# A change to a kernel

A Trainium2 kernel in raw Bass. Each change is traced through the code before it is run; then its result is given, and at the end why.

## The inputs

From the reference program:

~~~python
D_MODEL = 1024
BATCH = 1
SEQ = 256
DEPTH = 1
HEAD_DIM = 64
DIL_PAIRS = ((128, 1), (512, 4), (2048, 16))
DIL_HEADS_PER_GROUP = 4
DIL_HEADS = DIL_HEADS_PER_GROUP * len(DIL_PAIRS)
DIL_WIDTH = DIL_HEADS * HEAD_DIM
DIL_OUT_WIDTH = DIL_HEADS_PER_GROUP * HEAD_DIM
SWA_WINDOW = 128
SWA_Q_HEADS = 8
SWA_KV_HEADS = 2
SWA_Q_WIDTH = SWA_Q_HEADS * HEAD_DIM
SWA_KV_WIDTH = SWA_KV_HEADS * HEAD_DIM
ROPE_THETA = 500000.0
ROPE_DIM = HEAD_DIM // 4
D_FF = 4 * D_MODEL
BLOCK = 128
EPS = 1e-6
NEG = -1e30
IN_SIZES = (DIL_WIDTH, DIL_WIDTH, DIL_WIDTH, SWA_Q_WIDTH, SWA_KV_WIDTH, SWA_KV_WIDTH, D_MODEL, D_MODEL)
IN_WIDTH = sum(IN_SIZES)
DEPTH_2 = 2
MIX_WIDTH = D_MODEL
DIFF_WIDTH = MIX_WIDTH // 2
DIFF_HEADS = DIFF_WIDTH // (2 * HEAD_DIM)
SWA_WIDTH = MIX_WIDTH - DIFF_WIDTH
SWA_Q_HEADS_2 = SWA_WIDTH // HEAD_DIM
SWA_GROUP = SWA_Q_HEADS_2 // SWA_KV_HEADS
WINDOW = 128
D_FF_2 = ((8 * D_MODEL // 3 + 127) // 128) * 128
ROPE_THETA_2 = 10000.0
LN_EPS = 1e-5
def setup_inputs(seed=0):
    out = dict(first_inputs(seed))
    for name, value in second_inputs(seed + 1).items():
        if name != "x":
            out[name + "_2"] = value
    return out
def setup_inputs(seed=0):
    import zlib
    import numpy as np
    out = dict(_drawn_inputs(seed))
    spreads = {}
    factors = {'ln1_g': 8.0,
     'q_norm_a': 8.0,
     'k_norm_a': 8.0,
     'q_norm_b': 8.0,
     'k_norm_b': 8.0,
     'sinks': 64.0,
     'ln2_g': 9.488,
     'diff_lambda_2': 2.891,
     'diff_subln_g_2': 8.0,
     'swa_sink_2': 64.0}
    for name, (base, spread) in spreads.items():
        noise = np.random.default_rng([zlib.crc32(name.encode()), seed]).standard_normal(out[name].shape)
        drawn = base * np.exp(spread * noise) if base else spread * noise
        out[name] = __import__('jax').numpy.asarray(drawn.astype(out[name].dtype))
    for name, factor in factors.items():
        out[name] = (out[name] * factor).astype(out[name].dtype)
    return out
~~~

## The kernel

This version passes the check below. Parts that the changes do not touch are left out, as marked.

~~~python
import math
from contextlib import ExitStack
import numpy as np
import concourse.bass as bass
from concourse import mybir
P = 128
TOK = 256
TT = TOK // P
DM = 1024
KD = DM // P
HD = 64
N1 = 5120
DIL_W = 768
DIL_G, DIL_SLOTS = 3, 4
V1, QB1, KB1, VB1, QKV1 = 2 * DIL_W, 3 * DIL_W, 3 * DIL_W + 512, 3 * DIL_W + 640, 3 * DIL_W + 768
OA_W = DIL_SLOTS * HD
# ... lines 17 to 20 left out
LAYERS = 2
KV = 2
ALPHA = (2.0 * LAYERS) ** 0.25
# ... lines 24 to 36 left out
BW = 512
STRIP = (3, 3, 2)
# ... lines 39 to 44 left out
FFN_H = BW // 2
FFN_S = FF2 // FFN_H
PROJ2 = ((0, BW), (DK2, BW), (SQ2, BW), (SK2, 2 * KV * HD), (DV2, BW))
# ... lines 48 to 51 left out
T_LAYER = T_MLP + 2 * MLP_S
L_PROJ = FFN_S
# ... lines 54 to 59 stand in the diff
QK1_BANKS, QK2_BANKS = 9, 7
F32 = mybir.dt.float32
# ... lines 62 to 67 left out
def build(nc, x, positions, ln1_g, w_in, q_norm_a, k_norm_a, q_norm_b, k_norm_b, sinks, w_branch_a,
# ... lines 69 to 82 left out
    x_r = x[0].rearrange("(t p) n -> p t n", p=P)
    out_r = out[0].rearrange("(t p) n -> p t n", p=P)
    ctx = ExitStack()
    with ctx:
        def sb(name, shape, dt=F32):
            return ctx.enter_context(nc.sbuf_tensor(name, shape, dt))
        def sem(name):
            return ctx.enter_context(nc.semaphore(name))
# ... lines 91 to 93 left out
        xres = sb("xres", [P, TT, DM])
        xt_hi = sb("xt_hi", [P, KD, TOK], F32R)
        xt_lo = sb("xt_lo", [P, KD, TOK], F32R)
        ht_hi = sb("ht_hi", [P, BW // P, TOK], F32R)
        ht_lo = sb("ht_lo", [P, BW // P, TOK], F32R)
# ... lines 99 to 105 left out
        ln_b = sb("ln_b", [P, DM])
# ... lines 107 to 125 left out
        stats = sb("stats", [P, TT, 2, 6])
        mv = sb("mv", [P, TT, 2])
        lrs = sb("lrs", [P, TT])
# ... lines 129 to 152 left out
        mixed = proj[:, :, DM:2 * DM]
        mix_b = proj[:, :, 2 * DM:3 * DM]
        ps = ctx.enter_context(nc.psum_tensor("ps", [P, 8, BW], F32))
        loaded = [sem(f"loaded{j}") for j in range(SLOTS)]
        hi_done = [sem(f"hi_done{j}") for j in range(SLOTS)]
        lo_done = [sem(f"lo_done{j}") for j in range(SLOTS)]
        used = [sem(f"used{j}") for j in range(SLOTS)]
        x_loaded = sem("x_loaded")
        const_loaded = sem("const_loaded")
        g_loaded = sem("g_loaded")
        ident_ready = sem("ident_ready")
        mask_pool = sem("mask_pool")
        mask_mod = sem("mask_mod")
# ... lines 166 to 172 left out
        xt_src = sem("xt_src")
        xt_tr = sem("xt_tr")
        xt_hi_done = sem("xt_hi_done")
        xt_lo_done = sem("xt_lo_done")
# ... lines 177 to 194 left out
        hid_act = sem("hid_act")
# ... lines 196 to 202 stand in the diff
        var_ready = sem("var_ready")
# ... lines 204 to 220 left out
        def load(sp, slot, t, dst, src, inc=32):
            if not isinstance(t, int) or t > 0:
                sp.wait_ge(lo_done[slot], t)
            sp.dma_start(dst, src).then_inc(loaded[slot], inc)
# ... lines 225 to 235 left out
        def load_down(sp, t, s):
            k = 0
            for j, n in enumerate((2, 1, 1)):
                load(sp, j, t, raw[j][:, 0:2 * n, :].rearrange("p (k h) n -> p k (h n)", h=2),
                     w_down_r[s, :, k:k + n, :])
# ... lines 241 to 247 stand in the diff
            wi, wo = ffn_in_r[f], ffn_out_r[f]
# ... lines 249 to 256 left out
        def load_strip2(sp, t, l, j, slots):
            col, width = PROJ2[j]
            for q in slots:
                k = sum(STRIP[:q])
                load(sp, q, t, raw[q][:, 0:STRIP[q], 0:width], w_in2_r[l, :, k:k + STRIP[q], col:col + width])
        block = ctx.enter_context(nc.Block())
        @block.sync
        def _(sp):
            for t in range(TT):
                sp.dma_start(xres[:, t, :], x_r[:, t, :]).then_inc(x_loaded, 16)
            sp.dma_start(ln_g[:, :], ln1_g[0, :].partition_broadcast(P)).then_inc(g_loaded, 16)
            load_strip(sp, 0, w_in_r, 0, BW)
            with sp.Fori(1, S1) as s:
                load_strip(sp, s, w_in_r, s * BW, BW)
            load(sp, 0, T_BRANCH, raw[0][:, :, :].rearrange("p (k h) n -> p k (h n)", h=2), wa_r[:, 0:2, :])
            for j in (1, 2):
                load(sp, j, T_BRANCH, raw[j][:, :, :].rearrange("p (k h) n -> p k (h n)", h=2),
# ... lines 274 to 280 stand in the diff
                load_strip(sp, T_MLP - 1 + s * 2, w_up_r, s * BW, BW)
# ... lines 282 to 284 left out
            with sp.Fori(0, LAYERS) as l:
# ... lines 286 to 293 left out
                for s in range(2):
                    load_strip(sp, t + L_WOUT + s, w_out2_r[l], s * BW, BW)
                load_ffn_in(sp, t + L_FFN2, ffn_in_r[1], l, 0)
                load_ffn(sp, t + L_FFN2, 1, l)
# ... lines 298 to 304 stand in the diff
            pool.tensor_scalar(dst, src, scale, eps, ALU.mult, ALU.add)
            pool.drain()
            pool.tensor_tensor(dst, dst, half[:, 0:dst.shape[-1]], ALU.pow).then_inc(done, 1)
        def norm_pool(pool, q, T, n):
            for t in range(TT):
                for b in ((0, 1), range(2, n))[t]:
                    if b == 0:
                        pool.wait_ge(hi_done[1], T + 1)
                    m = pool.tensor_tensor(wlo[1][:, b, :], raw[1][:, b, :], whi[1][:, b, :].bitcast(F32), ALU.subtract)
                if t == 1:
                    m.then_inc(lo_done[1], 1)
                pool.wait_ge(var_ready, 2 * q + t + 1)
                pool.tensor_tensor(lrs[:, t:t + 1], mv[:, t, 1:2], ln_eps[:, :], ALU.add)
                pool.drain()
                pool.tensor_tensor(lrs[:, t:t + 1], lrs[:, t:t + 1], half[:, 0:1], ALU.pow).then_inc(lrs_ready, 1)
        def rms_pool(pool, i):
            for t in range(TT):
                pool.wait_ge(rms_sum, 2 * i + t + 1)
                rsqrt(pool, lrs[:, t:t + 1], mv[:, t, 1:2], 1.0 / DM, EPS1, rms_rstd)
        @block.gpsimd
        def _(pool):
            pool.memset(half[:, :], -0.5)
            pool.memset(ln_eps[:, :], EPS2 / ALPHA ** 2)
            pool.memset(per_head[:, :], 1.0 / (2 * HD))
            pool.memset(ident[:, :], 0.0)
# ... lines 330 to 335 stand in the diff
            for j, g in enumerate((q_norm_a, k_norm_a, q_norm_b, k_norm_b)):
                pool.dma_start(gain[:, j, :], g[0, :].partition_broadcast(P)).then_inc(const_loaded, 16)
            pool.dma_start(sink1[:, :], sinks[0, :].partition_broadcast(P)).then_inc(const_loaded, 16)
# ... lines 339 to 345 stand in the diff
            pool.iota(dist[:, :], [[1, P]], base=P, channel_multiplier=-1).then_inc(consts_set, 1)
            pool.drain()
# ... lines 348 to 354 left out
            pool.drain().then_inc(mask_pool, 1)
# ... lines 356 to 358 left out
            for s in range(S1_GATES, S1):
                pool.wait_ge(proj_out, 2 * s + 2)
                g = gates[:, :, (s - S1_GATES) * BW:(s - S1_GATES + 1) * BW]
                pool.tensor_scalar(g, g, 0.5, 0.5, ALU.mult, ALU.add).then_inc(gate_half, 1)
            rms_pool(pool, 1)
            with pool.Fori(0, LAYERS) as l:
# ... lines 365 to 367 left out
                pool.tensor_tensor(square[:, 0:TT * BW].rearrange("p (t n) -> p t n", t=TT), heads_out[:, :, 0:BW],
                                   heads_out[:, :, 0:BW], ALU.mult).then_inc(dsq, 1)
                pool.wait_ge(dsum_ready, l + 1)
                pool.tensor_tensor(drs[:, :], dss[:, :], per_head[:, :].to_broadcast([P, TT * 4]), ALU.mult)
                pool.drain()
                pool.tensor_scalar(drs[:, :], drs[:, :], 1.0, EPS2, ALU.mult, ALU.add)
                pool.drain()
# ... lines 375 to 377 left out
        def split_hi(act, slot, t, n, width=BW):
            act.wait_ge(loaded[slot], 32 * (t + 1))
            if not isinstance(t, int) or t > 0:
                act.wait_ge(used[slot], t)
            act.activation(whi[slot][:, 0:n, 0:width], raw[slot][:, 0:n, 0:width], ACT.Copy).then_inc(hi_done[slot], 1)
        def split_lo(dve, slot, t, n, width=BW):
            dve.wait_ge(hi_done[slot], t + 1)
            dve.tensor_tensor(wlo[slot][:, 0:n, 0:width], raw[slot][:, 0:n, 0:width],
                              whi[slot][:, 0:n, 0:width].bitcast(F32), ALU.subtract).then_inc(lo_done[slot], 1)
        def split_round(split, eng, t, width=BW, after=(3, 3), after_width=BW):
            split(eng, 2, t, STRIP[2], width)
            split(eng, 0, t + 1, after[0], after_width)
            split(eng, 1, t + 1, after[1], after_width)
        def gate_plan():
            blocks, at = [], 0
# ... lines 393 to 404 left out
        def xt_act(act, n, tiles=KD, toks=range(TT)):
            for t in toks:
                for b in range(2):
                    m = min(4, tiles - 4 * b)
                    act.wait_ge(xt_tr, 4 * n + 2 * t + b + 1)
                    act.activation(xt_hi[:, 4 * b:4 * b + m, t * P:(t + 1) * P],
                                   ps[:, 2 * t + b, 0:m * P].rearrange("p (k n) -> p k n", k=m),
                                   ACT.Copy).then_inc(xt_hi_done, 1)
        def paired(ap, heads):
            return ap.rearrange("p (g r d) -> p r g d", r=KV, d=HD)[:, heads // 4]
        def read_strip(act, done, parts, banks, func=ACT.Copy, scale=1.0):
            act.wait_ge(used[2], done)
            for t in range(TT):
                for col, width, dst in parts:
                    src, d = ps[:, banks[t], col:col + width], dst(t)
                    if len(d.shape) == 3:
                        src = src.rearrange("p (g d) -> p g d", d=HD)
                    m = act.activation(d, src, func, scale=scale)
                m.then_inc(proj_out, 1)
        def read_proj1(act, s):
# ... lines 425 to 427 left out
            if c < QB1 < c + BW:
                parts = [plain(0, QB1 - c), heads(QB1 - c, 0)]
            elif c < KB1 < c + BW:
                parts = [heads(0, 4), plain(KB1 - c, BW)]
            else:
                parts = [plain(0, BW)]
# ... lines 434 to 437 left out
        def read_proj2(act, t, j):
            col, width = PROJ2[j]
            if col == SQ2:
                parts = [(4 * r * HD, 4 * HD, lambda i, r=r: paired(proj[:, i, col:col + width], 4 * r)) for r in range(KV)]
            else:
                parts = [(0, width, lambda i: proj[:, i, col:col + width])]
# ... lines 444 to 492 left out
        def rms_act(act, i, toks=range(TT)):
            for t in toks:
                if i > 0:
                    act.wait_ge(res_ready, t + 1)
                act.activation(normed[:, t, :], xres[:, t, :], ACT.Square,
                               accum_out=mv[:, t, 1:2]).then_inc(rms_sum, 1)
        def hidden_act(act, g, done, par, ffn, tile0=None):
            w = FFN_H if ffn else BW
            for t in range(TT):
# ... lines 502 to 505 left out
                act.activation(hid_a[:, t, 0:w], ps[:, 2 * par + t, 0:w], ACT.Silu if ffn else ACT.Relu).then_inc(hid_act, 1)
# ... lines 507 to 535 left out
        def mlp_split(split, eng, t, s, mid, after):
# ... lines 537 to 539 left out
            split(eng, 1, t + 2 * s, 2)
            split(eng, 2, t + 2 * s, 2)
            split(eng, 0, t + 2 * s + 1, after[0])
# ... lines 543 to 557 stand in the diff
                    act.activation(cosb[:, :, :], part[:, :, :], ACT.Sin).then_inc(trig_ready, 1)
# ... lines 559 to 606 left out
            hidden_act(act, MLP_S - 1, mlp_up(MLP_S - 1) + 1, 1, False)
# ... lines 608 to 626 stand in the diff
                    if i >= 2:
# ... lines 628 to 632 left out
                xt_act(act, n + 2)
                split_hi(act, 0, t + L_WOUT + 1, 3)
                split_hi(act, 1, t + L_WOUT + 1, 3)
# ... lines 636 to 641 stand in the diff
                    m = min(4, tiles - 4 * b)
                    ks, tok = slice(4 * b, 4 * b + m), slice(t * P, (t + 1) * P)
                    dve.wait_ge(xt_hi_done, 4 * n + 2 * t + b + 1)
                    dve.tensor_tensor(xt_lo[:, ks, tok], ps[:, 2 * t + b, 0:m * P].rearrange("p (k n) -> p k n", k=m),
                                      xt_hi[:, ks, tok].bitcast(F32), ALU.subtract).then_inc(xt_lo_done, 1)
        def maxima(dve, first, base, u):
# ... lines 648 to 655 left out
            if u < UNITS // 2:
                if first:
# ... lines 658 to 662 left out
                    dve.drain()
                    dve.tensor_scalar(ntop[:, i, 0:1], top[:, i, 0:1], -1.0, None, ALU.mult).then_inc(top_ready, 1)
                    return
                dve.tensor_reduce(top[:, i, :], s.rearrange("p (r n) -> p r n", r=2)[:, :, 0:TOK], AX.X, ALU.max)
                dve.drain()
                dve.tensor_scalar(ntop[:, i, :], top[:, i, :], -SCALE, None, ALU.mult).then_inc(top_ready, 1)
# ... lines 669 to 674 left out
            dve.drain()
            dve.tensor_tensor(top[:, i, :], top[:, i, :], dsink[:, i, :], ALU.max)
            dve.drain()
# ... lines 678 to 693 left out
        def read_out(dve, first, base, u):
# ... lines 695 to 703 left out
            if u < UNITS // 2:
                cols = [u // TT * HD]
            else:
                g = (u - UNITS // 2) // TT
                cols = [(OA_W if first else BW) + (4 * r + g) * HD for r in range(KV)]
# ... lines 709 to 725 left out
        def norm_heads(dve, i):
# ... lines 727 to 731 left out
            dve.drain()
# ... lines 733 to 738 left out
            dve.drain()
# ... lines 740 to 744 left out
        def rotate_strip(dve, l, j):
            col = PROJ2[j][0]
            heads = 2 if col == SK2 else 8
            dve.drain()
            dve.wait_ge(proj_out, 2 * (S1 + S2 * l + j) + 2)
            for t in range(TT):
# ... lines 751 to 753 left out
                if t > 0:
                    dve.drain()
                m = rotate(dve, v[:, :, 0, :], v[:, :, 1, :], c, s, *tmp)
            m.then_inc(roped, 1)
        def rms_dve(dve, i, toks=range(TT)):
            dve.wait_ge(g_loaded, 16 * (i + 1))
# ... lines 760 to 766 stand in the diff
                dve.wait_ge(hid_act, 2 * g + t + 1)
                other = ps[:, 2 * par + t, w:2 * w] if ffn else hid_a[:, t, 0:w]
                dve.tensor_tensor(hid_b[:, t, 0:w], hid_a[:, t, 0:w], other, ALU.mult).then_inc(hid_ready, 1)
        def ht_dve(dve, g, par, ffn):
            k = (FFN_H if ffn else BW) // P
            for t in range(TT):
                tok = slice(t * P, (t + 1) * P)
                dve.wait_ge(ht_hi_done, 2 * g + t + 1)
                dve.tensor_tensor(ht_lo[:, 0:k, tok], ps[:, 2 * par + t, 0:k * P].rearrange("p (k n) -> p k n", k=k),
                                  ht_hi[:, 0:k, tok].bitcast(F32), ALU.subtract).then_inc(ht_lo_done, 1)
        def ffn_dve(dve, t, g, after0):
# ... lines 778 to 792 left out
            split_lo(dve, 2, t + FFN_S - 2, 4)
            ht_dve(dve, g + FFN_S - 2, 1, True)
            split_lo(dve, 0, t + FFN_S, after0)
# ... lines 796 to 817 stand in the diff
                if t == 0:
                    dve.wait_ge(g_loaded, 32 * (q + 2))
                dve.scalar_tensor_tensor(xres[:, t, :], xres[:, t, :], mv[:, t, 0:1], ln_g[:, :], ALU.subtract, ALU.mult)
# ... lines 821 to 839 stand in the diff
            dve.wait_ge(const_loaded, 16 * 10)
            dve.tensor_copy(pos_f[:, :, :], pos_i[:, :, :])
            dve.drain()
# ... lines 843 to 845 left out
            dve.drain()
            dve.tensor_scalar(turns[:, :, :], ang[:, :, :], 1.0 / (2 * math.pi), ROUND, ALU.mult, ALU.add)
            dve.drain()
            dve.tensor_scalar(turns[:, :, :], turns[:, :, :], ROUND, None, ALU.subtract)
            for c in TWO_PI:
                dve.drain()
                dve.scalar_tensor_tensor(ang[:, :, :], turns[:, :, :], -c, ang[:, :, :], ALU.mult, ALU.add)
            dve.drain()
            dve.tensor_scalar(ang[:, :, :], ang[:, :, :], PI_LOW, -PI_LOW, ALU.min, ALU.max)
            dve.drain()
            dve.scalar_tensor_tensor(part[:, :, :], ang[:, :, :], -1.0, ang[:, :, :], ALU.mult, ALU.min)
            dve.drain()
            dve.tensor_scalar(part[:, :, :], part[:, :, :], math.pi / 2, None, ALU.add).then_inc(ang_ready, 1)
        def stride_masks(dve):
            for b, bits in enumerate((3, 15)):
                dve.tensor_scalar(dist4[:, b, :], dist[:, :], bits, None, ALU.bitwise_and)
            dve.drain()
# ... lines 863 to 867 left out
        def lambdas_sums(dve):
            dve.tensor_tensor(dprod[:, :, :, :], dlam[:, :, 0:4:2, :], dlam[:, :, 1:4:2, :], ALU.mult)
            dve.drain()
            dve.tensor_reduce(dsum[:, :, :], dprod[:, :, :, :], AX.X, ALU.add).then_inc(lam_sum, 1)
        def lambdas(dve):
            dve.wait_ge(lam_exp, 1)
            for l, init in enumerate(LAMBDA_INIT):
                dve.scalar_tensor_tensor(lam[:, l:l + 1], dexp[:, l, 0:1], init, dexp[:, l, 1:2], ALU.add, ALU.subtract)
# ... lines 876 to 887 stand in the diff
                    lambdas_sums(dve)
# ... lines 889 to 901 left out
            for i in range(UNITS + 2):
# ... lines 903 to 906 left out
                if i >= 2:
                    if i == UNITS + 1:
                        dve.drain()
                    read_out(dve, True, 0, i - 2)
                if i == 2:
# ... lines 912 to 918 stand in the diff
            xt_dve(dve, 1, 6)
            dve.wait_ge(gate_half, S1 - S1_GATES)
            dve.wait_ge(used[0], T_BRANCH + 1)
# ... lines 922 to 924 left out
            split_lo(dve, 0, T_WOUT1, 3)
            dve.wait_ge(used[2], T_BRANCH + 1)
            for t in range(TT):
# ... lines 928 to 934 stand in the diff
            dve.wait_ge(used[2], T_WOUT1 + 1)
# ... lines 936 to 942 stand in the diff
            dve.wait_ge(used[2], T_WOUT1 + 2)
            dve.tensor_tensor(xres[:, 1, BW:DM], xres[:, 1, BW:DM], ps[:, 3, :], ALU.add).then_inc(res_ready, 1)
# ... lines 945 to 959 left out
            ht_dve(dve, MLP_S - 1, 1, False)
# ... lines 961 to 988 stand in the diff
                    if 1 <= i <= UNITS:
                        reciprocals(dve, False, base, i - 1)
                    if i >= 2:
                        if i == UNITS + 1:
                            dve.drain()
# ... lines 994 to 996 left out
                    if i == UNITS // 2 + 3:
                        dve.wait_ge(dsq, l + 1)
                        dve.tensor_reduce(dss[:, :].rearrange("p (t h) -> p t h", t=TT),
                                          square[:, 0:TT * BW].rearrange("p (t h d) -> p t h d", t=TT, d=2 * HD),
                                          AX.X, ALU.add).then_inc(dsum_ready, 1)
                    if i == UNITS // 2 + 5:
                        dve.wait_ge(drs_ready, l + 1)
                        v = heads_out[:, :, 0:BW].rearrange("p t (h d) -> p t h d", d=2 * HD)
                        for k in range(TT):
                            dve.tensor_tensor(v[:, k], v[:, k], drs[:, 4 * k:4 * k + 4].unsqueeze(2)
                                              .to_broadcast([P, 4, 2 * HD]), ALU.mult)
                        dve.drain()
# ... lines 1009 to 1015 stand in the diff
                dve.wait_ge(used[2], t + L_WOUT + 1)
                for k in range(TT):
# ... lines 1018 to 1026 stand in the diff
                pe.matmul(o, hi[:, k, tok], whi[slot][:, b, 0:width], start=start, stop=False)
                pe.matmul(o, hi[:, k, tok], wlo[slot][:, b, 0:width], start=False, stop=False)
                m = pe.matmul(o, lo[:, k, tok], whi[slot][:, b, 0:width], start=False, stop=stop)
            return m
        def tile_mm(pe, hi, lo, k, slot, b, t, bank, start, stop, width=BW):
            o, tok = ps[:, bank, 0:width], slice(t * P, (t + 1) * P)
            pe.matmul(o, hi[:, k, tok], whi[slot][:, b, 0:width], start=start, stop=False)
            pe.matmul(o, hi[:, k, tok], wlo[slot][:, b, 0:width], start=False, stop=False)
            return pe.matmul(o, lo[:, k, tok], whi[slot][:, b, 0:width], start=False, stop=stop)
        def strip_block(pe, t, k, banks, width=BW):
            slot = 0 if k < 3 else 1 if k < 6 else 2
            b = k - sum(STRIP[:slot])
            if b == 0:
                pe.wait_ge(lo_done[slot], t + 1)
            m = block_mm(pe, xt_hi, xt_lo, k, slot, b, banks, k == 0, k == KD - 1, width)
            if b == STRIP[slot] - 1:
                m.then_inc(used[slot], 1)
        def strip(pe, t, banks, width=BW, between=None, at=2):
            for k in range(KD):
                strip_block(pe, t, k, banks, width)
                if between is not None and k == at:
                    between()
# ... lines 1049 to 1065 stand in the diff
                    if t == 1 and b == chunks[slot] - 1:
# ... lines 1067 to 1074 stand in the diff
                    slot = 0 if k < 3 else 1 if k < 6 else 2
                    b = k - sum(STRIP[:slot])
                    if t == 0 and b == 0:
                        pe.wait_ge(lo_done[slot], T + 1)
                    m = tile_mm(pe, xt_hi, xt_lo, k, slot, b, t, bank0 + t, k == 0, k == KD - 1)
# ... lines 1080 to 1086 stand in the diff
            pe.wait_ge(xt_lo_done, 4 * n + 4)
        def qk_pe(pe, base, events, bank0, banks, src, tiles):
# ... lines 1089 to 1102 left out
        def scores(pe, first, base, u):
# ... lines 1104 to 1108 left out
            if u < UNITS // 2:
                h = u // TT
                if first:
                    parts = [(h % 2, 2 * g + h // 2, 6 + 2 * g + h // 2) for g in range(DIL_G)]
                else:
                    parts = [(c, h, 4 + h) for c in range(2)]
            else:
                g = (u - UNITS // 2) // TT
                parts = [(r, (12 if first else 8) + g, 16 if first else 12) for r in range(KV)]
# ... lines 1118 to 1152 left out
        def hid_tile_pe(pe, g, par, t, ffn):
            pe.wait_ge(hid_ready, 2 * g + t + 1)
            for k in range((FFN_H if ffn else BW) // P):
                m = pe.transpose(ps[:, 2 * par + t, k * P:(k + 1) * P], hid_b[:, t, k * P:(k + 1) * P], ident[:, :])
            m.then_inc(hid_tr, 1)
# ... lines 1158 to 1160 left out
        def ffn_in_chunk(pe, t, par, slot, between=None):
            pe.wait_ge(lo_done[slot], t + 1)
            for b in range(4):
                k = 4 * slot + b
                m = block_mm(pe, xt_hi, xt_lo, k, slot, b, pair(par), k == 0, k == KD - 1)
                if b == 3:
                    m.then_inc(used[slot], 1)
                if b == 1 and between is not None:
                    between()
        def last_in_chunk(pe, t, par):
            pe.wait_ge(lo_done[1], t + 1)
            for i in range(TT):
                for b in range(4):
                    m = tile_mm(pe, xt_hi, xt_lo, 4 + b, 1, b, i, 2 * par + i, False, b == 3)
                m.then_inc(in_tile0 if i == 0 else used[1], 1)
        def down(pe, t, slots, g, first, last):
            pe.wait_ge(ht_lo_done, 2 * g + 2)
            for slot, ks in slots:
                pe.wait_ge(lo_done[slot], t + 1)
                for i, k in enumerate(ks):
                    for h in range(2):
# ... lines 1182 to 1187 stand in the diff
                pe.wait_ge(ht_lo_done, 2 * g + i + 1)
                for slot, ks in slots:
                    if i == 0:
                        pe.wait_ge(lo_done[slot], t + 1)
                    for j, k in enumerate(ks):
                        for h in range(2):
                            m = tile_mm(pe, ht_hi, ht_lo, k, slot, 2 * j + h, i, 4 + 2 * i + h, False, k == slots[-1][1][-1])
                        if i == 0 and j == 0 and slot == slots[0][0]:
                            hid_tile_pe(pe, g, par, 1, ffn)
# ... lines 1197 to 1211 stand in the diff
                step(s, 1)
                step(s + 1, 0)
            step(FFN_S - 2, 1)
# ... lines 1215 to 1221 stand in the diff
            first_strip(pe, 0, normed, 0, STRIP)
# ... lines 1223 to 1253 left out
            for slot in range(3):
                pe.wait_ge(lo_done[slot], T_BRANCH + 1)
# ... lines 1256 to 1260 left out
                m.then_inc(used[slot], 1)
# ... lines 1262 to 1268 left out
            with pe.Fori(2, MLP_S, 2) as s:
# ... lines 1270 to 1279 stand in the diff
                    qk_pe(pe, qk, events, 4, 3, qk_src2, QK2_TILES)
# ... lines 1281 to 1294 left out
                for i in range(UNITS + 2):
# ... lines 1296 to 1299 left out
                    if i >= 2:
# ... lines 1301 to 1307 stand in the diff
        'ln_b_2']
# ... lines 1309 to 1321 left out
~~~

## The check

Each version is built for the chip and then run in the instruction-level simulator with its race detector on. The run must end, and the outputs must be finite and agree with the reference within bounds. A version can fail by a data race, a semaphore race, a deadlock, NaN or inf, wrong values, a read of memory that it has not written, or a refusal by the build. The simulator fills memory that was never written with NaN and refuses most reads of bytes that still belong to an earlier tile.

## Change 1, to the kernel above

~~~diff
--- before.py
+++ after.py
@@ -54,6 +54,7 @@
 L_WOUT = L_PROJ + S2
 L_FFN2 = L_WOUT + 2
 L_TRIPLES = L_FFN2 + FFN_S
+Y_PARTS = 7
 UNITS = 16
 XT1 = 4
 QK1_TILES, QK2_TILES = 17, 13
@@ -196,7 +197,7 @@
         hid_ready = sem("hid_ready")
         hid_tr = sem("hid_tr")
         in_tile0 = sem("in_tile0")
-        y_tile0 = sem("y_tile0")
+        y_part = sem("y_part")
         ht_hi_done = sem("ht_hi_done")
         ht_lo_done = sem("ht_lo_done")
         res_ready = sem("res_ready")
@@ -241,7 +242,7 @@
                 k += n
         def load_ln(sp, l, j):
             n = XT1 * (l + 1) + (0, 1, 3)[j]
-            sp.wait_ge(xt_src, 2 * n + 2)
+            sp.wait_ge(xt_src, 4 * n + 4)
             sp.dma_start(ln_g[:, :], ln_g_2[l, j, :].partition_broadcast(P)).then_inc(g_loaded, 16)
             sp.dma_start(ln_b[:, :], ln_b_2[l, j, :].partition_broadcast(P)).then_inc(g_loaded, 16)
         def load_ffn(sp, t, f, l):
@@ -274,7 +275,7 @@
                      wb_r[:, 2 * j - 2:2 * j, :])
             for s in range(2):
                 load_strip(sp, T_WOUT1 + s, w_out_r, s * BW, BW)
-            sp.wait_ge(xt_src, 2)
+            sp.wait_ge(xt_src, 4)
             sp.dma_start(ln_g[:, :], ln2_g[0, :].partition_broadcast(P)).then_inc(g_loaded, 16)
             load_strip(sp, T_MLP, w_up_r, 0, BW)
             with sp.Fori(1, MLP_S) as s:
@@ -298,7 +299,7 @@
                 load_ffn_in(sp, t + L_TRIPLES, ffn_in_r[0], LAYERS - 1, 0)
                 load_ffn_out(sp, t + L_FFN2 + FFN_S - 1, ffn_out_r[1], l, FFN_S - 1)
             for t in range(TT):
-                sp.wait_ge(xt_src, 2 * (XT1 + XT1 * LAYERS) + t + 1)
+                sp.wait_ge(xt_src, 4 * (XT1 + XT1 * LAYERS) + 2 * t + 2)
                 sp.dma_start(out_r[:, t, :], xres[:, t, :]).then_inc(stored, 16)
             sp.wait_ge(stored, 16 * TT)
         def rsqrt(pool, dst, src, scale, eps, done):
@@ -330,6 +331,7 @@
             pool.drain()
             pool.affine_select(out=ident[:, :], in_=ident[:, :], compare_op=ALU.not_equal, fill=1.0,
                                base=0, pattern=[[-1, P]], channel_multiplier=1).then_inc(ident_ready, 1)
+            rms_pool(pool, 0)
             with nc.allow_non_contiguous_dma(reason="positions, one to a partition"):
                 pool.dma_start(pos_i[:, 0, :], positions.rearrange("a (t p) -> p (a t)", p=P)).then_inc(const_loaded, 16)
                 pool.dma_start(pos_i[:, 1, :], positions_2.rearrange("a (t p) -> p (a t)", p=P)).then_inc(const_loaded, 16)
@@ -339,7 +341,6 @@
             pool.dma_start(sink2[:, :, :], swa_sink_2.partition_broadcast(P)).then_inc(const_loaded, 16)
             pool.dma_start(subg[:, :, :], diff_subln_g_2.partition_broadcast(P)).then_inc(const_loaded, 16)
             pool.dma_start(dlam[:, :, :, :], diff_lambda_2.partition_broadcast(P)).then_inc(const_loaded, 16)
-            rms_pool(pool, 0)
             for j, f in enumerate(INV_FREQ):
                 pool.memset(inv[:, j:j + 1], f)
             pool.memset(mask[:, :, :], 0.0)
@@ -543,15 +544,20 @@
             split(eng, 1, t + 2 * s + 1, after[1])
         @block.scalar
         def _(act):
+            for t in range(TT):
+                act.wait_ge(x_loaded, 16 * (t + 1))
+                rms_act(act, 0, (t,))
             split_hi(act, 0, 0, 3)
-            act.wait_ge(x_loaded, 16 * TT)
-            rms_act(act, 0)
+            xt_act(act, 0, toks=(0,))
             split_hi(act, 1, 0, 3)
-            xt_act(act, 0)
+            split_hi(act, 2, 0, 2)
+            xt_act(act, 0, toks=(1,))
             for s in range(S1_SOLID):
                 if s > 0:
                     read_proj1(act, s - 1)
-                split_round(split_hi, act, s)
+                    split_hi(act, 2, s, 2)
+                split_hi(act, 0, s + 1, 3)
+                split_hi(act, 1, s + 1, 3)
                 if s == 2:
                     act.wait_ge(ang_ready, 1)
                     act.activation(sinb[:, :, :], ang[:, :, :], ACT.Sin)
@@ -608,19 +614,25 @@
             ht_act(act, MLP_S - 1, 1, False)
             split_hi(act, 2, T_LAYER - 1, 2)
             split_hi(act, 0, T_LAYER, 4)
+            xt_act(act, XT1, toks=(0,))
             split_hi(act, 1, T_LAYER, 4)
             with act.Fori(0, LAYERS) as l:
                 t, g, n = T_LAYER + L_TRIPLES * l, MLP_S + 2 * FFN_S * l, XT1 * (l + 1)
-                xt_act(act, n)
+                xt_act(act, n, toks=(1,))
                 ffn_act(act, t, g, 2 * l, STRIP)
-                xt_act(act, n + 1)
+                xt_act(act, n + 1, toks=(0,))
+                split_hi(act, 2, t + L_PROJ, STRIP[2])
+                xt_act(act, n + 1, toks=(1,))
                 for j in range(S2):
                     if j > 0:
                         read_proj2(act, t, j - 1)
                     if j in (2, 3):
                         read_qk(act, QK1_BANKS + QK2_BANKS * l, (2 * j - 4, 2 * j - 3), 4, QK2_TILES, 3)
                     after = PROJ2[j + 1][1] if j + 1 < S2 else BW
-                    split_round(split_hi, act, t + L_PROJ + j, PROJ2[j][1], after_width=after)
+                    if j > 0:
+                        split_hi(act, 2, t + L_PROJ + j, STRIP[2], PROJ2[j][1])
+                    split_hi(act, 0, t + L_PROJ + j + 1, 3, after)
+                    split_hi(act, 1, t + L_PROJ + j + 1, 3, after)
                 read_qk(act, QK1_BANKS + QK2_BANKS * l, (4, 5, 6), 4, QK2_TILES, 3)
                 read_proj2(act, t, S2 - 1)
                 for i in range(UNITS + 2):
@@ -636,6 +648,7 @@
                 split_round(split_hi, act, t + L_WOUT + 1, after=(4, 4))
                 xt_act(act, n + 3)
                 ffn_act(act, t + L_FFN2, g + FFN_S, 2 * l + 1, (4, 4))
+                xt_act(act, n + 4, toks=(0,))
         def xt_dve(dve, n, tiles=KD, toks=range(TT)):
             for t in toks:
                 for b in range(2):
@@ -760,7 +773,7 @@
             for t in toks:
                 dve.wait_ge(rms_rstd, 2 * i + t + 1)
                 dve.scalar_tensor_tensor(normed[:, t, :], xres[:, t, :], lrs[:, t:t + 1], ln_g[:, :],
-                                         ALU.mult, ALU.mult).then_inc(xt_src, 1)
+                                         ALU.mult, ALU.mult).then_inc(xt_src, 2)
         def hidden_dve(dve, g, par, ffn):
             w = FFN_H if ffn else BW
             for t in range(TT):
@@ -796,22 +809,20 @@
             split_lo(dve, 2, t + FFN_S - 1, 4)
             hidden_dve(dve, g + FFN_S - 1, 0, True)
             ht_dve(dve, g + FFN_S - 1, 0, True)
-        def norm_dve(dve, q, n, done, ffn, split=None):
-            def add(t):
-                if t == 0:
-                    dve.wait_ge(y_tile0, q + 3)
+        def norm_dve(dve, q, n, done, ffn, parts, split=None, split2=None, rest=True):
+            def add(t, h):
+                xs, y = xres[:, t, h * BW:(h + 1) * BW], ps[:, (4 + 2 * t + h) if ffn else (2 * h + t), :]
+                if ffn and (t, h) != (1, 1):
+                    dve.wait_ge(y_part, parts + 2 * t + h + 1)
+                elif t == 0:
+                    dve.wait_ge(y_part, parts + 1)
                 else:
                     dve.wait_ge(used[2], done)
-                if ffn:
-                    dve.scalar_tensor_tensor(xres[:, t, :], ps[:, 4 + 2 * t:6 + 2 * t, :].rearrange("p b n -> p (b n)"),
-                                             0.5 / ALPHA, xres[:, t, :], ALU.mult, ALU.add)
-                else:
-                    dve.scalar_tensor_tensor(xres[:, t, BW:DM], ps[:, 2 + t, :], 1.0 / ALPHA, xres[:, t, BW:DM],
-                                             ALU.mult, ALU.add)
+                dve.scalar_tensor_tensor(xs, y, (0.5 if ffn else 1.0) / ALPHA, xs, ALU.mult, ALU.add)
+            def stat(t, h):
+                dve.drain()
+                dve.bn_stats(stats[:, t, h, :], xres[:, t, h * BW:(h + 1) * BW])
             def centre(t):
-                dve.drain()
-                for h in range(2):
-                    dve.bn_stats(stats[:, t, h, :], xres[:, t, h * BW:(h + 1) * BW])
                 dve.drain()
                 dve.bn_aggr(mv[:, t, :], stats[:, t, :, :].rearrange("p h n -> p (h n)")).then_inc(var_ready, 1)
                 dve.drain()
@@ -821,19 +832,30 @@
             def scale(t):
                 dve.drain()
                 dve.wait_ge(lrs_ready, 2 * q + t + 1)
-                dve.scalar_tensor_tensor(xres[:, t, :], xres[:, t, :], lrs[:, t:t + 1], ln_b[:, :],
-                                         ALU.mult, ALU.add).then_inc(xt_src, 1)
-            add(0)
+                for h in range(2):
+                    cols = slice(h * BW, (h + 1) * BW)
+                    dve.scalar_tensor_tensor(xres[:, t, cols], xres[:, t, cols], lrs[:, t:t + 1], ln_b[:, cols],
+                                             ALU.mult, ALU.add).then_inc(xt_src, 1)
+            halves = range(2) if ffn else (1,)
+            for h in range(2):
+                if h in halves:
+                    add(0, h)
+                stat(0, h)
             centre(0)
             scale(0)
-            add(1)
+            if ffn:
+                add(1, 0)
             if split is not None:
                 split()
-            if n is not None:
-                xt_dve(dve, n, toks=(0,))
+            xt_dve(dve, n, toks=(0,))
+            if split2 is not None:
+                split2()
+            add(1, 1)
+            for h in range(2):
+                stat(1, h)
             centre(1)
             scale(1)
-            if n is not None:
+            if rest:
                 xt_dve(dve, n, toks=(1,))
         def angles(dve):
             dve.wait_ge(consts_set, 1)
@@ -876,12 +898,17 @@
                 dve.tensor_scalar(subg[:, l, :], subg[:, l, :], 1.0 - init, None, ALU.mult)
         @block.vector
         def _(dve):
+            rms_dve(dve, 0)
             split_lo(dve, 0, 0, 3)
-            rms_dve(dve, 0)
+            xt_dve(dve, 0, toks=(0,))
             split_lo(dve, 1, 0, 3)
-            xt_dve(dve, 0)
+            split_lo(dve, 2, 0, 2)
+            xt_dve(dve, 0, toks=(1,))
             for s in range(S1_SOLID):
-                split_round(split_lo, dve, s)
+                if s > 0:
+                    split_lo(dve, 2, s, 2)
+                split_lo(dve, 0, s + 1, 3)
+                split_lo(dve, 1, s + 1, 3)
                 if s == 0:
                     angles(dve)
                     stride_masks(dve)
@@ -912,7 +939,7 @@
                     norm_heads(dve, 3)
                 for j, s, n in splits.get(i, []):
                     split_lo(dve, j, s, n)
-            dve.drain().then_inc(xt_src, 2)
+            dve.drain().then_inc(xt_src, 4)
             for i in sorted(k for k in splits if k >= UNITS + 2):
                 for j, s, n in splits[i]:
                     split_lo(dve, j, s, n)
@@ -928,7 +955,7 @@
                 dve.tensor_tensor(mix_b[:, t, :], ps[:, 4 + 2 * t:6 + 2 * t, :].rearrange("p b n -> p (b n)"),
                                   gates[:, t, DM:2 * DM], ALU.mult)
                 dve.drain()
-                dve.tensor_tensor(mixed[:, t, :], mixed[:, t, :], mix_b[:, t, :], ALU.add).then_inc(xt_src, 1)
+                dve.tensor_tensor(mixed[:, t, :], mixed[:, t, :], mix_b[:, t, :], ALU.add).then_inc(xt_src, 2)
             split_lo(dve, 1, T_WOUT1, 3)
             xt_dve(dve, 2)
             split_round(split_lo, dve, T_WOUT1)
@@ -936,7 +963,7 @@
             for t in range(TT):
                 dve.tensor_tensor(xres[:, t, 0:BW], xres[:, t, 0:BW], ps[:, t, :], ALU.add)
             split_lo(dve, 2, T_WOUT1 + 1, STRIP[2])
-            dve.wait_ge(y_tile0, 1)
+            dve.wait_ge(y_part, 1)
             dve.tensor_tensor(xres[:, 0, BW:DM], xres[:, 0, BW:DM], ps[:, 2, :], ALU.add).then_inc(res_ready, 1)
             rms_dve(dve, 1, (0,))
             split_lo(dve, 0, T_MLP, 3)
@@ -961,28 +988,31 @@
             split_lo(dve, 2, T_LAYER - 1, 2)
             for t in range(TT):
                 if t == 0:
-                    dve.wait_ge(y_tile0, 2)
+                    dve.wait_ge(y_part, 2)
                 else:
                     split_lo(dve, 0, T_LAYER, 4)
+                    xt_dve(dve, XT1, toks=(0,))
                     dve.wait_ge(used[2], T_LAYER)
                 dve.tensor_tensor(xres[:, t, :], xres[:, t, :], ps[:, 4 + 2 * t:6 + 2 * t, :].rearrange("p b n -> p (b n)"),
-                                  ALU.add).then_inc(xt_src, 1)
+                                  ALU.add).then_inc(xt_src, 2)
             split_lo(dve, 1, T_LAYER, 4)
             with dve.Fori(0, LAYERS) as l:
                 t, g, n, q = T_LAYER + L_TRIPLES * l, MLP_S + 2 * FFN_S * l, XT1 * (l + 1), 3 * l
                 base = UNITS * (l + 1)
-                dve.drain()
+                xt_dve(dve, n, toks=(1,))
                 dve.tensor_copy(lamc[:, :], lam[:, ds(l, 1)])
                 dve.tensor_copy(sinkc[:, :], sink2[:, ds(l, 1), :])
                 dve.tensor_copy(subgc[:, :], subg[:, ds(l, 1), :])
-                xt_dve(dve, n)
                 ffn_dve(dve, t, g, STRIP[0])
-                norm_dve(dve, q, n + 1, t + FFN_S, True)
+                norm_dve(dve, q, n + 1, t + FFN_S, True, 2 + Y_PARTS * l, split2=lambda: split_lo(dve, 2, t + L_PROJ, STRIP[2]))
                 for j in range(S2):
                     if j > 0:
                         rotate_strip(dve, l, j - 1)
                     after = PROJ2[j + 1][1] if j + 1 < S2 else BW
-                    split_round(split_lo, dve, t + L_PROJ + j, PROJ2[j][1], after_width=after)
+                    if j > 0:
+                        split_lo(dve, 2, t + L_PROJ + j, STRIP[2], PROJ2[j][1])
+                    split_lo(dve, 0, t + L_PROJ + j + 1, 3, after)
+                    split_lo(dve, 1, t + L_PROJ + j + 1, 3, after)
                 for i in range(UNITS + 2):
                     if i < UNITS:
                         maxima(dve, False, base, i)
@@ -1009,7 +1039,7 @@
                         for k in range(TT):
                             dve.tensor_tensor(v[:, k], v[:, k], subgc[:, :].unsqueeze(1)
                                               .to_broadcast([P, 4, 2 * HD]), ALU.mult)
-                dve.drain().then_inc(xt_src, 2)
+                dve.drain().then_inc(xt_src, 4)
                 xt_dve(dve, n + 2)
                 split_lo(dve, 0, t + L_WOUT + 1, 3)
                 split_lo(dve, 1, t + L_WOUT + 1, 3)
@@ -1018,9 +1048,10 @@
                     xs = xres[:, k, 0:BW]
                     dve.scalar_tensor_tensor(xs, ps[:, k, :], 1.0 / ALPHA, xs, ALU.mult, ALU.add)
                 split_lo(dve, 2, t + L_WOUT + 1, STRIP[2])
-                norm_dve(dve, q + 1, n + 3, t + L_WOUT + 2, False, lambda: split_lo(dve, 0, t + L_FFN2, 4))
+                norm_dve(dve, q + 1, n + 3, t + L_WOUT + 2, False, 5 + Y_PARTS * l,
+                         split=lambda: split_lo(dve, 0, t + L_FFN2, 4))
                 ffn_dve(dve, t + L_FFN2, g + FFN_S, 4)
-                norm_dve(dve, q + 2, None, t + L_TRIPLES, True)
+                norm_dve(dve, q + 2, n + 4, t + L_TRIPLES, True, 6 + Y_PARTS * l, rest=False)
         def block_mm(pe, hi, lo, k, slot, b, banks, start, stop, width=BW):
             for t in range(TT):
                 o, tok = ps[:, banks[t], 0:width], slice(t * P, (t + 1) * P)
@@ -1049,17 +1080,19 @@
         def pair(par):
             return (2 * par, 2 * par + 1)
         def xt_tile_pe(pe, n, t, src, tiles=KD):
-            pe.wait_ge(xt_src, 2 * n + t + 1)
             for b in range(2):
+                pe.wait_ge(xt_src, 4 * n + 2 * t + b + 1)
                 for i, k in enumerate(range(4 * b, min(4 * b + 4, tiles))):
                     m = pe.transpose(ps[:, 2 * t + b, i * P:(i + 1) * P], src[:, t, k * P:(k + 1) * P], ident[:, :])
                 m.then_inc(xt_tr, 1)
-        def first_strip(pe, n, src, T, chunks, width=BW, at=5):
+        def first_strip(pe, n, src, T, chunks, width=BW, at=2, turned=False):
             seq = [(slot, b) for slot, blocks in enumerate(chunks) for b in range(blocks)]
-            xt_tile_pe(pe, n, 0, src)
-            pe.wait_ge(xt_lo_done, 4 * n + 2)
+            if not turned:
+                xt_tile_pe(pe, n, 0, src)
             for t in range(TT):
                 for k, (slot, b) in enumerate(seq):
+                    if k % 4 == 0:
+                        pe.wait_ge(xt_lo_done, 4 * n + 2 * t + k // 4 + 1)
                     if t == 0 and b == 0:
                         pe.wait_ge(lo_done[slot], T + 1)
                     m = tile_mm(pe, xt_hi, xt_lo, k, slot, b, t, t, k == 0, k == KD - 1, width)
@@ -1067,8 +1100,6 @@
                         m.then_inc(used[slot], 1)
                     if t == 0 and k == at:
                         xt_tile_pe(pe, n, 1, src)
-                if t == 0:
-                    pe.wait_ge(xt_lo_done, 4 * n + 4)
         def last_strip(pe, T, bank0):
             for t in range(TT):
                 for k in range(KD):
@@ -1080,7 +1111,7 @@
                     if t == 1 and b == STRIP[slot] - 1:
                         m.then_inc(used[slot], 1)
                 if t == 0:
-                    m.then_inc(y_tile0, 1)
+                    m.then_inc(y_part, 1)
         def xt_pe(pe, n, src, tiles=KD):
             for t in range(TT):
                 xt_tile_pe(pe, n, t, src, tiles)
@@ -1182,6 +1213,21 @@
                         m = block_mm(pe, ht_hi, ht_lo, k, slot, 2 * i + h, (4 + h, 6 + h), first and k == 0,
                                      last and slot == slots[-1][0] and k == slots[-1][1][-1])
                 m.then_inc(used[slot], 1)
+        def last_down_ffn(pe, t, g):
+            hid_tile_pe(pe, g, 0, 0, True)
+            for i in range(TT):
+                pe.wait_ge(ht_lo_done, 2 * g + i + 1)
+                if i == 0:
+                    pe.wait_ge(lo_done[2], t + 1)
+                for h in range(2):
+                    for k in range(2):
+                        m = tile_mm(pe, ht_hi, ht_lo, k, 2, 2 * k + h, i, 4 + 2 * i + h, False, k == 1)
+                        if i == 0 and h == 0 and k == 0:
+                            hid_tile_pe(pe, g, 0, 1, True)
+                    if i == 1 and h == 1:
+                        m.then_inc(used[2], 1)
+                    else:
+                        m.then_inc(y_part, 1)
         def last_down(pe, t, slots, g, par, ffn):
             hid_tile_pe(pe, g, par, 0, ffn)
             for i in range(TT):
@@ -1197,15 +1243,15 @@
                     if i == 1:
                         m.then_inc(used[slot], 1)
                 if i == 0:
-                    m.then_inc(y_tile0, 1)
+                    m.then_inc(y_part, 1)
         FFN_DOWN = ((2, (0, 1)),)
         MLP_DOWN = ((0, (0, 1)), (1, (2,)), (2, (3,)))
-        def ffn_pe(pe, t, g, n):
+        def ffn_pe(pe, t, g, n, turned):
             def step(s, par, first=False):
                 ffn_in_chunk(pe, t + s, par, 0, lambda: hid_tr_pe(pe, g + s - 1, 1 - par, True))
                 ffn_in_chunk(pe, t + s, par, 1)
                 down(pe, t + s - 1, FFN_DOWN, g + s - 1, first, False)
-            first_strip(pe, n, xres, t, (4, 4))
+            first_strip(pe, n, xres, t, (4, 4), turned=turned)
             step(1, 1, True)
             step(2, 0)
             with pe.Fori(3, FFN_S - 2, 2) as s:
@@ -1215,7 +1261,7 @@
             ffn_in_chunk(pe, t + FFN_S - 1, 0, 0, lambda: hid_tr_pe(pe, g + FFN_S - 2, 1, True))
             down(pe, t + FFN_S - 2, FFN_DOWN, g + FFN_S - 2, False, False)
             last_in_chunk(pe, t + FFN_S - 1, 0)
-            last_down(pe, t + FFN_S - 1, FFN_DOWN, g + FFN_S - 1, 0, True)
+            last_down_ffn(pe, t + FFN_S - 1, g + FFN_S - 1)
         @block.tensor
         def _(pe):
             pe.wait_ge(ident_ready, 1)
@@ -1270,10 +1316,11 @@
                 step(s, 0)
                 step(s + 1, 1)
             last_down(pe, T_LAYER - 1, MLP_DOWN, MLP_S - 1, 1, False)
+            xt_tile_pe(pe, XT1, 0, xres)
             with pe.Fori(0, LAYERS) as l:
                 t, g, n = T_LAYER + L_TRIPLES * l, MLP_S + 2 * FFN_S * l, XT1 * (l + 1)
                 base, qk = UNITS * (l + 1), QK1_BANKS + QK2_BANKS * l
-                ffn_pe(pe, t, g, n)
+                ffn_pe(pe, t, g, n, True)
                 out0 = 2 * (S1 + S2 * l)
                 def turn(events, heads):
                     pe.wait_ge(roped, 4 * (l + 1) + heads)
@@ -1301,7 +1348,8 @@
                         outputs(pe, False, base, i - 2)
                 first_strip(pe, n + 2, heads_out, t + L_WOUT, STRIP)
                 last_strip(pe, t + L_WOUT + 1, 2)
-                ffn_pe(pe, t + L_FFN2, g + FFN_S, n + 3)
+                ffn_pe(pe, t + L_FFN2, g + FFN_S, n + 3, False)
+                xt_tile_pe(pe, n + 4, 0, xres)
 _INS = ['x', 'positions', 'ln1_g', 'w_in', 'q_norm_a', 'k_norm_a', 'q_norm_b', 'k_norm_b', 'sinks', 'w_branch_a',
         'w_branch_b', 'w_out', 'ln2_g', 'w_up', 'w_down', 'positions_2', 'w_in_2', 'w_out_2', 'diff_lambda_2',
         'diff_subln_g_2', 'swa_sink_2', 'ffn1_w_in_2', 'ffn1_w_out_2', 'ffn2_w_in_2', 'ffn2_w_out_2', 'ln_g_2',
~~~

### Trace

1. The diff, in order.
 - `Y_PARTS = 7`; semaphore `y_tile0` becomes `y_part`.
 - `load_ln`, the `ln2_g` load and the output stores: `xt_src` thresholds rescaled from 2 to 4 per turn.
 - Pool: `rms_pool(pool, 0)` moved ahead of the constant DMAs.
 - ACT start: a wait on `x_loaded` and a square per tile, reading `xres`, writing `normed` and `mv`; slot 2's first split moved between the tiles' `xt_act`.
 - ACT layers: `xt_act` split by tile; tile 0 of turns `XT1` and `n + 4` moved ahead of the loop edge.
 - `rms_dve` adds 2 to `xt_src`.
 - `norm_dve`: adds, statistics and scale by 512-column halves; new `parts`, `split2`, `rest`.
 - DVE start and layers: the matching reorder; drains and mixes add 4 or 2; one drain removed.
 - PE: `xt_tile_pe` waits by half, `first_strip` waits by half with `at=2` and `turned`, new `last_down_ffn` (banks 4 to 7), and `xt_tile_pe` calls before the loop and at its end.

2. `xt_src` totals. Each turn must give 4. Turn 0: `rms_dve` gives 2 per tile. Turn 1: the drain gives 4. Turn 2: `mixed` gives 2 per tile. Turn 3: `rms_dve(1)`. Turn 4: the residual add gives 2 per tile, so 20 at loop entry. In a layer, each norm gives 1 per half, four in all, and the heads drain gives 4: four turns, 16. Layer 0 leaves 36, layer 1 leaves 52. The stores wait for `4 * (4 + 8) + 2 * t + 2`, which is 50 and 52. `load_ln` for l=0, j=0 waits for 20; for j=1, n=5, it waits for 24, after the previous norm's last use of `ln_g` and `ln_b`. The totals agree.

3. Does a half-wait in `xt_tile_pe` cover the columns read? b=0 transposes k 0 to 3, columns 0 to 511, at `4*n + 2*t + 1`; the norm's first increment comes from `cols` 0 to 511. b=1 takes the second. Where a producer adds 2 at once, both waits are met by a full tile. All producers are DVE instructions, a strict FIFO queue with increments on completion. Closed.

4. `y_part` totals. `last_strip` at T_WOUT1 + 1 brings 1 and the MLP `last_down` brings 2. In a layer, `last_down_ffn` increments at (0,0), (0,1), (1,0): 3; `last_strip`: 1; the second `last_down_ffn`: 3. That is 7. For l=0 the norms wait 3, 4, 5 with parts=2, then 6 with parts=5, then 7, 8, 9 with parts=6. Layer 1 starts from 9, and `2 + 7` agrees. (1,1) waits for `used[2]`, incremented on the last matmul.

5. Banks of `last_down_ffn`: `4 + 2*i + h`, matching `down`'s `(4 + h, 6 + h)`; block `2*k + h` matches `2 * i + h`. The first add reads bank 4 while PE writes 5, and so on; no bank is read before its last matmul. The transpose placed after the first matmul goes to bank 1. After `ht_lo_done >= 2*g + 2`, banks 0 and 1 have been read, so `xt_tile_pe` of the next turn may write them. Closed.

6. `first_strip` with half-waits. At k=0, t=0 it waits `xt_lo_done >= 4n+1` and writes bank 0, whose transposes ACT and DVE have read. DVE may still read bank 1, a different bank. k=4 waits 4n+2 before t=1 later writes bank 1. Tile 1's transposes take banks 2 and 3; in turn n+3 those hold `last_strip` results, but `xt_src >= 4n+3` follows `add(1, 1)` and `scale(1)`. Closed.

7. Can the new order deadlock? In the FFN norm, DVE runs `xt_dve` tile 0, then `split2`, which needs `hi_done[2]` at t+L_PROJ+1. ACT reaches that split after `xt_act(n + 1, toks=(0,))` and needs `used[2] >= t + FFN_S`, the increment of `last_down_ffn`. PE then does k 0 to 2 from slot 0 and waits for tile 1, which needs nothing from PE beyond that. k=3 needs `lo_done[1]`, which `norm_pool` gives before its second variance wait. At the start, ACT does split 0, tile 0, split 1, split 2, tile 1, and DVE follows the same order; PE needs slot 0 for k up to 2 only. No cycle. For n+4 in the last layer, tile 0 is transposed, turned by ACT and DVE, and left unused; every wait is satisfied. `ffn_act`'s body is left out.

8. The removed drain at the loop head: `xres` there is read by PE through `xt_src`, not by DVE. `lamc` copies read `lam`, written by `lambdas` ahead of the explicit `dve.drain().then_inc(xt_src, 4)`. In `norm_dve` each `stat` drains before its `bn_stats`, and `centre` drains before `bn_aggr`. Closed.

9. The start on ACT:
 `act.wait_ge(x_loaded, 16 * (t + 1))`
 `rms_act(act, 0, (t,))`
 with the producers on SP:
 `for t in range(TT): sp.dma_start(xres[:, t, :], x_r[:, t, :]).then_inc(x_loaded, 16)`.
 Is `x_loaded >= 16` proof that tile 0 landed? Nothing stands between the two DMAs on SP, so both are in flight on one semaphore. The Trainium skill, on why a DMA increments by 16, says each participating engine's last descriptor posts a +1, and that two DMAs in flight sharing a semaphore can pass the lower threshold before the first has fully landed, the later one's early completions filling the count. It adds that completion is not FIFO per issuing engine. A 128-partition tile runs on 16 engines: 10 increments from tile 0 and 6 from tile 1 make 16 while six engines' shares of tile 0 are missing.

10. Does another line order it? The split that follows waits on `loaded[0]`, but it now comes after both squares. No other wait precedes the t=0 square. The old line `act.wait_ge(x_loaded, 16 * TT)` needed all 32 increments and so was sound. Among the other printed DMA waits, `const_loaded` 160 and `stored` 32 use full totals, and `g_loaded` pairs wait on multiples of 32. Thus the t=0 wait for 16 can be met by either DMA's increments, and `rms_act` reads `xres[:, 0, :]` behind it. The suspicion stands.

11. Weighing. The counts, banks and order of the larger rework close. The new wait for 16 on a semaphore that two unordered DMAs raise is there on every schedule, at the very start of ACT's queue, and it is the ambiguity a semaphore-race check looks for. The same fault might be named a data race on `xres` tile 0, but the ambiguous wait is its root. The forecast is a semaphore race on `x_loaded`; a pass remains possible if the detector treats the two DMAs of one queue as finishing in order.

Verdict before the run: it fails with a semaphore race (chance of passing: 14 in 100).

### Result

The version failed with a semaphore race.

~~~text
SemaphoreRace: Activation (I-812) waits for semaphore $112 x_loaded >= 16, which can be met by SP (I-52) (incremented it to 16) and also by SP (I-53) (incremented it to 32): on hardware the wait may pass after either.
~~~

## Trying a fix

Steps 9 and 10 found it: I-52 and I-53 are SP's loads of `xres` tiles 0 and 1, both raising `x_loaded`, and I-812 is ACT's t=0 wait for 16. Each tile needs its own semaphore; making SP wait between the loads would serialize them. Other printed DMA waits show no such slip.

~~~diff
--- before.py
+++ after.py
@@ -159,5 +159,5 @@
         lo_done = [sem(f"lo_done{j}") for j in range(SLOTS)]
         used = [sem(f"used{j}") for j in range(SLOTS)]
-        x_loaded = sem("x_loaded")
+        x_loaded = [sem(f"x_loaded{t}") for t in range(TT)]
         const_loaded = sem("const_loaded")
         g_loaded = sem("g_loaded")
@@ -265,5 +265,5 @@
         def _(sp):
             for t in range(TT):
-                sp.dma_start(xres[:, t, :], x_r[:, t, :]).then_inc(x_loaded, 16)
+                sp.dma_start(xres[:, t, :], x_r[:, t, :]).then_inc(x_loaded[t], 16)
             sp.dma_start(ln_g[:, :], ln1_g[0, :].partition_broadcast(P)).then_inc(g_loaded, 16)
             load_strip(sp, 0, w_in_r, 0, BW)
@@ -546,5 +546,5 @@
         def _(act):
             for t in range(TT):
-                act.wait_ge(x_loaded, 16 * (t + 1))
+                act.wait_ge(x_loaded[t], 16)
                 rms_act(act, 0, (t,))
             split_hi(act, 0, 0, 3)
~~~

Each semaphore now has one DMA that brings it to 16, so the wait before each square proves that its tile landed, and tile 0 still starts before tile 1 arrives. One more semaphore is taken. A left-out use of `x_loaded` would break on the list, and a later fault of the large reorder may have been hidden. The counts and banks of steps 2 to 6 hold, so a pass is likely. Chance of passing: 83 in 100.

The patched version passed the check.

The run confirms that the race on `x_loaded` is gone and that no second fault shows in the check; the patched version was not run on a chip. The patch cures the fault and adds no order beyond each tile's own load. It gives up one semaphore and no part of the change. Another place to mend was ACT's wait: 32 before both squares would do, at the price of the start per tile.

## Why change 1 failed

The rule comes from the message and agrees with the Trainium skill on DMAs: two loads in flight on one semaphore can together meet a threshold below their total, so that threshold does not show which of them landed. Before the change, `act.wait_ge(x_loaded, 16 * TT)` needed every increment of both loads. By the skill page a chip could read stale `xres`; this kernel was not run on one.

The trace in hindsight. Steps 9 and 10 decided it, and they hold. The recounts hold too: `xt_src` at 20, 36 and 52, and 7 `y_part` increments a layer. Step 7 rests in part on the left-out body of `ffn_act`, as it says. The patched version's pass settles for the checker the open doubts of steps 2 to 8, since it keeps that rework and alters only `x_loaded`. Step 11's alternative naming, a data race on `xres`, was not what was reported. The trace named no second fault.

To carry over. When a change splits one wait for the total of several DMAs into a wait per DMA, check whether those DMAs can be in flight together on the same semaphore; if so, a partial threshold does not identify which one landed.
